# A change to a kernel

A Trainium2 kernel in Tile. Each change is traced through the code before it is run; then its result is given, and at the end why.

## The inputs

From the reference program:

~~~python
D_MODEL = 1024
BATCH = 1
SEQ = 512
DEPTH = 1
D_POOL = D_MODEL // 2
POOL_WINDOWS = (2, 4, 8, 16)
N_POOL_GROUPS = len(POOL_WINDOWS)
POOL_GROUP_DIM = D_POOL // N_POOL_GROUPS
V_HEAD_DIM = 64
N_HEADS = (D_MODEL // 2) // V_HEAD_DIM
D_ATTN = N_HEADS * V_HEAD_DIM
D_MIX = D_POOL + D_ATTN
QK_NOPE_DIM = 64
QK_ROPE_DIM = 32
QK_DIM = QK_NOPE_DIM + QK_ROPE_DIM
Q_LORA_RANK = D_MODEL // 4
KV_LORA_RANK = D_MODEL // 8
ROPE_THETA = 10000.0
Q_BLOCK = 128
D_IN_PROJ = D_POOL + Q_LORA_RANK + KV_LORA_RANK + QK_ROPE_DIM
N_EXPERTS = 32
TOP_K = 4
D_EXPERT = D_MODEL
SWIGLU_ALPHA = 1.702
SWIGLU_LIMIT = 7.0
MOE_BLOCK = 128
RMS_EPS = 1e-6
H_A = 4
DK_A = 128
DV_A = 128
W_A = H_A * DV_A
CONV_W = 4
CHUNK = 64
H_B = 4
R_KV = 128
DV_B = 128
W_B = H_B * DV_B
H_IDX = 8
D_IDX = 64
TOPK_MAX = 256
N_BUCKETS = 32
MAX_EXACT = 16
MAX_DIST = 128
EPS = 1e-6
SPLITS = (3 * W_A, W_A, H_A, H_A, H_B * R_KV, R_KV, W_B, H_IDX * D_IDX, D_IDX, H_IDX)
D_IN = 3792
def setup_inputs(seed=0):
    out = dict(first_inputs(seed))
    for name, value in second_inputs(seed + 1).items():
        if name != "x":
            out[name + "_2"] = value
    return out
def setup_inputs(seed=0):
    import zlib
    import numpy as np
    out = dict(_drawn_inputs(seed))
    spreads = {}
    factors = {'b_gate_up': 8.0,
     'b_down': 8.0,
     'b_ada_2': 4.433,
     'g_gdn_2': 14.35,
     'g_kv_2': 8.0,
     'rel_bias_2': 2.917,
     'g_post_2': 3.882}
    for name, (base, spread) in spreads.items():
        noise = np.random.default_rng([zlib.crc32(name.encode()), seed]).standard_normal(out[name].shape)
        drawn = base * np.exp(spread * noise) if base else spread * noise
        out[name] = __import__('jax').numpy.asarray(drawn.astype(out[name].dtype))
    for name, factor in factors.items():
        out[name] = (out[name] * factor).astype(out[name].dtype)
    return out
~~~

## The kernel

This version passes the check below. Parts that the changes do not touch are left out, as marked.

~~~python
import math
from contextlib import ExitStack
import ml_dtypes
import numpy as np
import concourse.bass as bass
import concourse.tile as tile
from concourse import mybir
F32 = mybir.dt.float32
BF = mybir.dt.bfloat16
I32 = mybir.dt.int32
F32R = mybir.dt.float32r
U32 = mybir.dt.uint32
# ... lines 13 to 17 left out
NEXP = 32
MAGIC = 12582912.0
_COLS = {}
# ... lines 21 to 25 left out
for _n, _w in (("ident", 128), ("g_attn", 8), ("tri", 128), ("cmask", 128), ("iota", 128), ("invrow", 16), ("invcol", 1),
               ("sgncol", 1), ("poolfix", 64), ("pcol", 1), ("pcol4", 1), ("jcol", 1), ("dumr", 1), ("sel", 128), ("grp", 4), ("kadd", 1), ("caps", 32), ("eye4", 32),
# ... lines 28 to 63 left out
def _const_cols():
    c = {}
    p = np.arange(128)
    c["ident"] = np.eye(128)
    c["tri"] = (p[:, None] < p[None, :]).astype(np.float32)
    c["cmask"] = np.where(p[None, :] <= p[:, None], 0.0, NEG)
    c["iota"] = np.broadcast_to(p[None, :], (128, 128))
# ... lines 71 to 79 left out
    c["pcol"] = p[:, None]
# ... lines 81 to 89 left out
def layout(inputs):
    f = lambda n: np.asarray(inputs[n])
    col = lambda a: np.ascontiguousarray(np.asarray(a).reshape(-1, 128).T)
    pk = _const_cols()
    pk["g_attn"] = col(f("g_attn_norm"))
    pk["g_q_a"] = col(f("g_q_a"))
    pk["g_kv_a"] = col(f("g_kv_a"))
    pk["b_pool"] = col(f("b_pool"))
    pk["pool_scale"] = col(f("pool_scale"))
    pk["g_out_pool"] = col(f("g_out_pool"))
    pk["g_out_attn"] = col(f("g_out_attn"))
    pk["g_ffn"] = col(f("g_ffn_norm"))
    pk["c"] = col(f("c_2"))
    pk["b_ada"] = col(f("b_ada_2"))[:, :16]
    pk["g_pre"] = col(f("g_pre_2"))
    cpk = np.zeros((128, _NCOL), np.float32)
    for n, (o, w) in _COLS.items():
        cpk[:, o:o + w] = pk[n]
    pk2 = _const_cols2()
    pk2["conv"] = np.ascontiguousarray(f("conv_w_2")[0].reshape(4, 12, 128).transpose(2, 1, 0)).reshape(128, 48)
    pk2["dtb"] = np.broadcast_to(f("dt_bias_2"), (128, 4))
    pk2["alog"] = np.broadcast_to(f("a_log_2"), (128, 4))
    pk2["g_gdn"] = col(f("g_gdn_2"))
    pk2["g_kv"] = col(f("g_kv_2"))
    pk2["g_kvr"] = np.broadcast_to(f("g_kv_2"), (128, 128))
    cp2 = np.concatenate([pk2[n] for n in _COL2], -1)
    kc = lambda w: np.ascontiguousarray(w.reshape(-1, 128, w.shape[-1]).transpose(1, 0, 2))
    w_in = kc(f("w_in")[0])
# ... lines 118 to 134 left out
    d = {
# ... lines 136 to 147 left out
        "w_s": np.concatenate([kc(wq2).reshape(128, 2048), wkv2,
                               f("w_pool")[0].transpose(1, 0, 2).reshape(128, 512)], -1),
        "w_out": kc(f("w_out")[0]),
        "w_router": kc(f("w_router")[0]),
# ... lines 152 to 162 left out
def expert_plan():
# ... lines 164 to 166 left out
    while any(pools.values()):
        want = 4 if pe < 0 else 2
        pick = min((n for n in pools if pools[n]), key=lambda n: (abs(n - want), -len(pools[n])))
# ... lines 170 to 174 left out
def build(tc, ia, out, dbg=None):
    nc = tc.nc
    ctx = ExitStack()
    V, A, G, T, S = nc.vector, nc.scalar, nc.gpsimd, nc.tensor, nc.sync
    mul, add, sub, mx, mn = ALU.mult, ALU.add, ALU.subtract, ALU.max, ALU.min
    def dump(name, src):
        if dbg is not None and name in dbg:
            S.dma_start(dbg[name], src)
    def bcast(ap, n=128):
        return bass.AP(tensor=ap.tensor, offset=ap.offset, ap=[[0, n], *list(ap.ap)[1:]])
    with ctx:
        cp = ctx.enter_context(tc.tile_pool(name="cp", bufs=1))
# ... lines 187 to 189 left out
        mid = vctx.enter_context(tc.tile_pool(name="mid", bufs=1))
# ... lines 191 to 200 left out
        C = lambda n: cpk[:, _COLS[n][0]:_COLS[n][0] + _COLS[n][1]]
        ident = C("ident")
# ... lines 203 to 206 left out
        trib = cp.tile([128, 128], BF, name="trib")
        onesb = cp.tile([128, 128], BF, name="onesb")
        ones = cp.tile([128, 128], F32, name="ones")
        V.memset(ones, 1.0)
        V.memset(onesb, 1.0)
        def rstd(o, m):
            G.tensor_tensor(o, m, mhalf[:, :o.shape[-1]], op=ALU.pow)
        modT = cp.tile([128, 2, 8], F32, name="modT")
        gpost = cp.tile([128, 1024], F32, name="gpost")
        Gp = mid.tile([128, 4, 32], F32, name="Gp")
        Rk = mid.tile([128, 4, 32], F32, name="Rk")
        R = mid.tile([128, 4, 32, 6], BF, name="R")
# ... lines 219 to 224 stand in the diff
        order, caps = expert_plan()
        chunks = [(i, q) for i in range(32) for q in range(6)]
        loaded, regs = {}, {}
        rings = {"w": wr, "x": xw, "v": vr, "u": ur, "z": zr}
        def load_chunk(k, eng=S):
            i, q = chunks[k]
            key = PAT[(k - 1) % 9] if k else "z"
            load_q(i, q, which(i, eng), key, eng)
        def which(i, eng=S):
            if i < 2:
                return slice(i, i + 1)
            if (i, eng) not in regs:
                s = order[i]
                regs[i, eng] = eng.value_load(perm[0:1, s:s + 1], min_val=0, max_val=31)
            return bass.ds(regs[i, eng], 1)
        def load_q(i, q, e, key, eng=S):
            w = rings[key].tile([128, 4096], F32, name="ew", tag=key)
# ... lines 242 to 249 left out
        hgs = [mid.tile([128, 1024], F32, name="hg0")]
        G.memset(hgs[0], 0.0)
        iyg = {k: [mid.tile([128, 4], dt, name=f"{k}{j}") for j in range(4)] for k, dt in (("iy", I32), ("gt", F32))}
        def prep_a(i, pool, bank, gates=None):
            s = order[i]
            rows_of(i, i, caps[s], lambda t: R[:, t, s, :], lambda t: Rk[:, t, s:s + 1], pool, bank, gates)
        def rows_of(i, turn, ng, cols, place, pool, bank, gates=None):
            n = 32 * ng
            oh = pool.tile([128, 4, 128], BF, name="oh", bufs=1 if i == 0 else 2)
            for t in range(4):
                V.tensor_scalar(oh[:, t, :n], C("iota")[:, :n], place(t), None, op0=ALU.is_equal)
            p = bank()
# ... lines 262 to 274 left out
            if gates:
                gates()
                p = bank()
# ... lines 278 to 280 left out
            V.tensor_scalar(rw[:n, 2:3], rw[:n, 2:3], C("dumr")[:n], None, op0=add)
            V.scalar_tensor_tensor(rw[:n, 0:1], sl[:n, 5:6], C("pcol4")[:n], rw[:n, 2:3], op0=mul, op1=add)
# ... lines 283 to 285 left out
            for c in range(2):
                V.tensor_scalar(rx[:n, c], C("grp")[:n], rw[:n, c:c + 1], None, op0=mul)
            ST[i] = dict(ng=ng, n=n, hg=hg, rx=rx, turn=turn)
        def prep_r(i, bank):
            st = ST[i]
            n, ng = st["n"], st["ng"]
            p = bank()
            T.matmul(p[:, :8], C("sel")[:n], st["rx"][:n].rearrange("p c g -> p (c g)"), start=True, stop=True)
            pv = p[:, :8].rearrange("p (c g) -> p g c", c=2)[:, :ng]
            iy, gt = iyg["iy"][st["turn"] % 4], iyg["gt"][st["turn"] % 4]
            V.tensor_scalar(iy[:, :ng], pv[:, :, 0], C("jcol"), None, op0=add)
            V.tensor_copy(gt[:, :ng], pv[:, :, 1])
            st.update(iy=iy, gt=gt)
# ... lines 299 to 308 left out
        with tc.tile_pool(name="t1", bufs=1) as tp, tc.tile_pool(name="ps1", bufs=1, space=PSUM) as ps:
            k4 = lambda name: tp.tile([128, 1024], F32, name=name, tag="k4", bufs=3)
            t2k = lambda name: tp.tile([128, 512], F32, name=name, tag="s2k", bufs=4)
            pmm = lambda name="pmm": ps.tile([128, 512], F32, name=name, tag="mm", bufs=3)
            ptp = lambda: ps.tile([128, 4, 128], F32, name="ptp", tag="tp", bufs=3)
# ... lines 314 to 325 left out
            posb = t2k("posb").bitcast(I32)
# ... lines 327 to 364 left out
            def norm_x(t):
                m, r = ssq[:, t:t + 1], rr[:, t:t + 1]
                A.activation(sq, x_t[t], AF.Square, scale=1 / 32.0, accum_out=m)
# ... lines 368 to 370 left out
            def trans_x(t):
                for hf in range(2):
                    p = ptp()
                    for c in range(4):
                        T.transpose(p[:, c], x_t[t][:, 128 * (4 * hf + c):128 * (4 * hf + c) + 128], ident)
                    V.tensor_tensor(hT[:, 4 * hf:4 * hf + 4, 128 * t:128 * t + 128], p,
                                    C("g_attn")[:, 4 * hf:4 * hf + 4, None].to_broadcast([128, 4, 128]), op=mul)
            kr = tp.tile([128, 4, 32], F32, name="kr", tag="sa")
            kro = tp.tile([128, 4, 32], F32, name="kro", tag="sb")
            krt = tp.tile([128, 4, 16], F32, name="krt")
            krx = latb[:, 1536:2048].rearrange("p (t a b) -> p t a b", t=4, a=4)
            def latent(t):
                p = pmm()
# ... lines 384 to 386 left out
                A.activation(sq[:, :256], p[:, :256], AF.Square, scale=1 / 16.0, accum_out=ms[:, 0:1])
                A.activation(sq[:, :128], p[:, 256:384], AF.Square, scale=128 ** -0.5, accum_out=ms[:, 1:2])
                V.tensor_scalar(ms, ms, EPS, None, op0=add)
                rstd(ms, ms)
                A.activation(kr[:, t], p[:, 384:416], AF.Copy)
                V.tensor_scalar(lat[t][:, :256], p[:, :256], ms[:, 0:1], None, op0=mul)
                V.tensor_scalar(lat[t][:, 256:], p[:, 256:384], ms[:, 1:2], None, op0=mul)
            def trans_lat(t):
                p = ptp()
                for c in range(3):
                    T.transpose(p[:, c], lat[t][:, 128 * c:128 * c + 128], ident)
                sl = slice(128 * t, 128 * t + 128)
                A.activation(qnT[:, 0, sl], p[:, 0], AF.Copy, scale=C("g_q_a")[:, 0:1])
                A.activation(qnT[:, 1, sl], p[:, 1], AF.Copy, scale=C("g_q_a")[:, 1:2])
                V.tensor_scalar(kvT[:, sl], p[:, 2], C("g_kv_a"), None, op0=mul)
# ... lines 402 to 407 left out
            def rope_1():
# ... lines 409 to 411 left out
                V.tensor_scalar(ang[:, :512], ang[:, :512], C("invcol"), None, op0=mul)
                V.tensor_tensor(ang[:, 512:].rearrange("p (t i) -> p t i", t=4),
                                posf[:, :, None].to_broadcast([128, 4, 16]),
                                C("invrow")[:, None, :].to_broadcast([128, 4, 16]), op=mul)
                V.tensor_scalar(kk, ang, 1.0 / (2 * math.pi), MAGIC, op0=mul, op1=add)
                V.tensor_scalar(kk, kk, MAGIC, None, op0=sub)
# ... lines 418 to 425 left out
            def rope_2():
# ... lines 427 to 430 left out
                for i, o in ((0, 64), (1, 0)):
                    V.tensor_scalar(tab[i][o:o + 32], cs[o:o + 32, :512], SCL, None, op0=mul)
                    V.tensor_scalar(tab[i][o + 32:o + 64], sn[o + 32:o + 64, :512], C("sgncol")[o + 32:o + 64], SCL,
                                    op0=mul, op1=mul)
            def rope_k():
                V.tensor_tensor(kro[:, :, :16], kr[:, :, :16], cst, op=mul)
                V.tensor_tensor(krt, kr[:, :, 16:], snt, op=mul)
                V.tensor_tensor(kro[:, :, :16], kro[:, :, :16], krt, op=sub)
# ... lines 439 to 441 left out
                V.tensor_copy(krx, kro[:, :, None, :].to_broadcast([128, 4, 4, 32]))
            def trans_k():
                p = ptp()
                for t in range(4):
                    T.transpose(p[:, t], krx[:, t].rearrange("p a b -> p (a b)"), ident)
                V.tensor_copy(krT.rearrange("p (t s) -> p t s", t=4), p)
            def bias_rows():
# ... lines 449 to 451 left out
                for hf in range(2):
                    p = pmm()
                    T.matmul(p[:4, :320], boh[:, 640:644], boh[:, 320 * hf:320 * hf + 320], start=True, stop=True)
                    A.activation(frs[:, 320 * hf:320 * hf + 320], p[:4, :320], AF.Copy)
# ... lines 456 to 461 left out
            def bias_flip(h):
                b = tbr.pop(h)
                for k in range(2):
                    p = pmm()
# ... lines 466 to 473 left out
            def feat(g):
# ... lines 475 to 478 left out
                A.activation(u[:, 16:], p, AF.Copy)
# ... lines 480 to 486 left out
                G.tensor_tensor(src[:, 16:32], src[:, 16:32], C("poolfix")[:, 16 * g:16 * g + 16], op=mul)
                srcs[g] = src
            def diff(g):
                u = up[g]
                V.scalar_tensor_tensor(u[:, 16:], srcs[g][:, 16:], 2.0 ** -(g + 1), u[:, 16:], op0=mul, op1=sub)
            def pool(g):
                p = pmm()
                T.matmul(p, wpool[:, g], up[g][:, 16:], start=True, stop=True)
                q = t2k("sqp")
                A.activation(q, p, AF.Square, scale=C("pool_scale")[:, g:g + 1], bias=bps[:, g:g + 1])
                V.tensor_scalar(mix[0][:, g], p, C("b_pool")[:, g:g + 1], gsc[:, g:g + 1], op0=add, op1=mul)
                return q
            def pool_sum(g, q):
                for t in range(4):
                    T.matmul(pst[:, t:t + 1], q[:, 128 * t:128 * t + 128], ones[:, 0:1],
                             start=(g == 3 and t == 0), stop=False, skip_group_check=True)
# ... lines 503 to 509 left out
            def mod_begin():
                A.activation(sc, C("c"), AF.Tanh, scale=0.5)
                V.tensor_scalar(sc, sc, 0.5, 0.5, op0=mul, op1=add)
                V.tensor_tensor(sc, sc, C("c"), op=mul)
# ... lines 514 to 525 left out
            def mod_sum():
                pm = pmm()
                for i in range(16):
                    T.matmul(pm[:, i:i + 1], macc[:, 128 * i:128 * i + 128], ones[:, 0:1], start=i == 0,
                             stop=i == 15, skip_group_check=True)
                modf = modT.rearrange("p a b -> p (a b)")
                V.tensor_tensor(modf, pm[:, :16], C("b_ada"), op=add)
                V.scalar_tensor_tensor(modT[:, 1], modT[:, 1], 1.0, C("g_pre"), op0=add, op1=mul)
                for hf in range(2):
                    sl = slice(512 * hf, 512 * hf + 512)
                    p = pmm()
# ... lines 537 to 544 left out
            def keys(i):
                p = pmm()
                T.matmul(p, wkv[:, 128 * i:128 * i + 128], kvT, start=True, stop=True)
                A.activation(KT[0:64, 2 * i], p[0:64], AF.Copy)
                A.activation(KT[64:128, 2 * i + 1], p[64:128], AF.Copy)
                V.tensor_copy(KT[64:128, 2 * i], krT[64:128])
                V.tensor_copy(KT[0:64, 2 * i + 1], krT[0:64])
            def query(h):
                p = pmm()
# ... lines 554 to 556 left out
            def value(t):
                p = pmm()
                T.matmul(p, kvT[:, 128 * t:128 * t + 128], wkv[:, 512:], start=True, stop=True)
                A.activation(vv[:, t], p, AF.Copy)
            norms, sct = {}, {}
            def scores(n):
                h, i = divmod(n, 4)
                w = 128 * (i + 1)
                p = pmm()
# ... lines 566 to 570 left out
            def expo(n, p, st, w):
                e = t2k("pe")
                A.activation(e[:, :w], p[:, :w], AF.Exp, bias=st[:, 0:1], accum_out=st[:, 1:2])
# ... lines 574 to 579 left out
            def trans(n):
                h, i = divmod(n, 4)
                e = sct.pop(n)
                p = ptp()
                for j in range(i + 1):
                    T.transpose(p[:, j], e[:, 128 * j:128 * j + 128], ident)
                A.activation(pts[:, h % 2, :i + 1, 128 * i:128 * i + 128], p[:, :i + 1], AF.Copy)
            def pv(pr):
# ... lines 588 to 592 left out
                A.activation(mix[0][:, 4 + pr], p, AF.Copy, scale=C("g_out_attn")[:, pr:pr + 1])
                q = t2k("sqa")
                A.activation(q, p, AF.Square)
                return q
            def pv_sum(q):
                for t in range(4):
                    T.matmul(pst[:, 4 + t:5 + t], q[:, 128 * t:128 * t + 128], ones[:, 0:1],
                             start=False, stop=False, skip_group_check=True)
# ... lines 601 to 621 left out
            V.tensor_copy(identb, ident)
            V.tensor_copy(cmaskb, C("cmask"))
            V.tensor_copy(trib, C("tri"))
            V.tensor_tensor(bps, C("b_pool"), C("pool_scale"), op=mul)
            V.tensor_tensor(gsc, C("g_out_pool"), C("pool_scale"), op=mul)
            p4 = tp.tile([128, 1], F32, name="p4")
            V.tensor_scalar(p4, C("pcol"), 4.0, None, op0=mul)
# ... lines 629 to 639 left out
            V.tensor_copy(R[:, :, :, 0], p4[:, :, None].to_broadcast([128, 4, 32]))
            for t in range(4):
                V.memset(R[:, t, :, 1], 512.0 * t - 2048.0)
            V.memset(R[:, :, :, 5], 1.0)
# ... lines 644 to 708 left out
                    load_chunk(1)
            for k in (2, 4, 5, 3, 0):
                load_chunk(k)
            rp = tp.tile([128, 8], F32, name="rp")
            V.tensor_scalar(rp, pst, 1 / 512.0, EPS, op0=mul, op1=add)
            rpo = tp.tile([128, 8], F32, name="rpo")
            rstd(rpo[:, :4], rp[:, :4])
            rstd(rpo[:, 4:], rp[:, 4:])
            rr2 = tp.tile([128, 4], F32, name="rr2")
            V.tensor_tensor(wrt, wrt, C("g_ffn")[:, :, None].to_broadcast([128, 8, 32]), op=mul)
# ... lines 719 to 725 stand in the diff
            tv = tp.tile([128, 4, 8], F32, name="tv")
            ntv = tp.tile([128, 4], F32, name="ntv")
            def out_part(t, part):
                pp = [pmm() for _ in range(2)]
                for c in range(4):
                    for hf in range(2):
                        T.matmul(pp[hf], mix[0][:, 4 * part + c, 128 * t:128 * t + 128], wout[part][:, c, 512 * hf:512 * hf + 512],
                                 start=c == 0, stop=c == 3)
                for hf in range(2):
                    o = x1[t][:, 512 * hf:512 * hf + 512]
                    V.scalar_tensor_tensor(o, pp[hf], rpo[:, 4 * part + t:4 * part + t + 1], o, op0=mul, op1=add)
            def finish(t):
                m = rr2[:, t:t + 1]
                A.activation(sq, x1[t], AF.Square, scale=1 / 32.0, accum_out=m)
# ... lines 740 to 747 left out
            def trans_x1(t):
                xTs[t] = k4("xT").rearrange("p (c s) -> p c s", c=8)
                for hf in range(2):
                    p = ptp()
                    for c in range(4):
                        T.transpose(p[:, c], x1[t][:, 128 * (4 * hf + c):128 * (4 * hf + c) + 128], ident)
                    if t == 3 and hf:
                        V.tensor_copy(xTs[t][:, 4 * hf:4 * hf + 4], p)
                    else:
                        A.activation(xTs[t][:, 4 * hf:4 * hf + 4], p, AF.Copy)
            def route(t):
                xT = xTs.pop(t)
                for c in range(8):
                    T.matmul(pl[:, t], xT[:, c], wrt[:, c], start=c == 0, stop=c == 7, skip_group_check=True)
                V.scalar_tensor_tensor(lg[:, t], pl[:, t], rr2[:, t:t + 1], brt, op0=mul, op1=add)
                V.max(tv[:, t], lg[:, t])
                V.tensor_copy(top[:, t, 0:4], tv[:, t, 0:4])
                V.match_replace(rep[:, t], top[:, t], lg[:, t], -3.0e38)
                V.tensor_scalar(msk[:, t], rep[:, t], -1.0e38, None, op0=ALU.is_lt)
                V.tensor_scalar(ntv[:, t:t + 1], tv[:, t, 0:1], -1.0, None, op0=mul)
                A.activation(ex[:, t], lg[:, t], AF.Exp, bias=ntv[:, t:t + 1])
            def count(t):
                T.matmul(pc[:32, :1], msk[:, t], onesb[:, 0:1], start=t == 0, stop=t == 3, skip_group_check=True)
# ... lines 771 to 785 left out
                if t:
                    route(t - 1)
            count(2)
            route(3)
            count(3)
            pk0 = pmm()
            T.matmul(pk0[:, :4], trib, msk[:, :, 0], start=True, stop=False)
            for t in range(3):
                T.matmul(pk0[:, t + 1:4], onesb, msk[:, t, 0:1].to_broadcast([128, 3 - t]), start=False, stop=t == 2)
# ... lines 795 to 801 stand in the diff
                V.scalar_tensor_tensor(ex, rep, -1.0e38, ex, op0=ALU.is_lt, op1=mul)
                V.tensor_reduce(gs, ex, axis=mybir.AxisListType.X, op=add)
# ... lines 804 to 854 stand in the diff
            if dbg is not None and "hd" in dbg:
                S.dma_start(dbg["hd"], hdram[:512])
        with tc.tile_pool(name="mo", bufs=1) as mp, \
                tc.tile_pool(name="ps2", bufs=1, space=PSUM) as ps:
            nload = [10]
            def more(n):
                while nload[0] < min(n, len(chunks)):
                    load_chunk(nload[0])
                    nload[0] += 1
            hgs.append(mp.tile([128, 1024], F32, name="hg1"))
            A.activation(hgs[1], C("pcol").to_broadcast([128, 1024]), AF.Copy, scale=0.0)
            pix = lambda: ps.tile([128, 512], F32, name="pix", tag="ix", bufs=1)
            spacer = mp.tile([1, 1], F32, name="spacer")
            turn = [0, 1]
            bank = lambda name: ps.tile([128, 512], F32, name=name, tag="a", bufs=5)
            bank2 = lambda name: ps.tile([128, 512], F32, name=name, tag="b", bufs=2)
            pieces = {}
            def cut():
                zt = zr.tile([128, 4096], F32, name="zt", tag="z")
                o = 0
                for key, n, width in (("gu", 2, 512), ("ac", 3, 256), ("aT", 4, 256), ("ysb", 4, 256)):
                    pieces[key] = [zt[:, o + width * k:o + width * k + width] for k in range(n)]
                    o += n * width
            def slot(key):
                pieces[key].append(pieces[key].pop(0))
                return pieces[key][-1]
            def bias(i):
                r = turn[1] % 2
                turn[1] += 1
                e = bass.ds(regs["o"], 1) if i == "o" else which(i)
                S.dma_start(bsrc[r:128:32, 0:2], ia["b_gu"][e, :].rearrange("o (h j m) -> (o j) h m", h=2, j=4))
                S.dma_start(bsrc[r:128:32, 2], ia["b_dn"][e, :].rearrange("o (j m) -> (o j) m", j=4))
                BS[i] = r
            def prep_b(i, hf):
                st = ST[i]
                n = st["n"]
                if hf == 0:
                    st["hT"] = mp.tile([128, 8, 128], F32, name="hT2", bufs=2)
                p = bank2("pht").rearrange("p (c n) -> p c n", c=4)
                for c in range(4):
                    c8 = 4 * hf + c
                    T.transpose(p[:, c, :n], st["hg"][:n, 128 * c8:128 * c8 + 128], ident[:n, :n])
                V.tensor_tensor(st["hT"][:, 4 * hf:4 * hf + 4, :n], p[:, :, :n],
                                C("g_ffn")[:, 4 * hf:4 * hf + 4, None].to_broadcast([128, 4, n]), op=mul)
                if hf:
                    st["bb"] = mp.tile([128, 3, 256], F32, name="bb", bufs=2)
                    V.stream_shuffle(st["bb"].rearrange("p h m -> p (h m)"), bsrc.rearrange("p h m -> p (h m)"),
                                     [BS.pop(i)] * 32)
            def gate_up(i, g, kc, p):
                st = ST[i]
                w = loaded[i, kc // 2].rearrange("p (k h j m) -> p k h j m", k=2, h=2, j=4)
                for j in range(4):
                    T.matmul(p[32 * j:32 * j + 32], st["hT"][:, kc, 32 * g:32 * g + 32], w[:, kc % 2, :, j],
                             start=kc == 0, stop=kc == 7)
            def act(i, g, p):
# ... lines 910 to 913 left out
                sg = mp.tile([128, 256], F32, name="sg", bufs=2)
# ... lines 915 to 920 left out
            def act_t(a):
                p = bank2("pat")[:, :256].rearrange("p (h n) -> p h n", h=2)
                for h in range(2):
                    T.transpose(p[:, h], a[:, 128 * h:128 * h + 128], ident)
                aT = slot("aT").rearrange("p (h n) -> p h n", h=2)
                A.activation(aT, p, AF.Copy)
# ... lines 927 to 946 left out
            def beyond():
                cn = mp.tile([128, 32], F32, name="cn")
                us = mp.tile([128, 2, 32], F32, name="us")
                ue = mp.tile([128, 32], F32, name="ue")
                un = mp.tile([128, 32], F32, name="un")
                EE = mp.tile([128, 4, 32], F32, name="EE")
                nu = mp.tile([1, 1], I32, name="nu")
                p = ps.tile([128, 512], F32, name="pix", tag="ix", bufs=1)
                for t in range(4):
                    T.matmul(p[:, :32], onesb, mkb[:, t], start=t == 0, stop=t == 3)
                V.tensor_tensor(cn, p[:, :32], C("caps"), op=sub)
                V.tensor_scalar(cn, cn, 0.0, 15.5, op0=mx, op1=add)
                V.tensor_scalar(un, cn, 1 / 32.0, MAGIC, op0=mul, op1=add)
                V.tensor_scalar(un, un, MAGIC, None, op0=sub)
                V.tensor_copy(us[:, 0], un)
                for k in range(5):
                    a, b = us[:, k % 2], us[:, (k + 1) % 2]
                    V.tensor_copy(b, a)
                    V.tensor_tensor(b[:, 2 ** k:], a[:, 2 ** k:], a[:, :32 - 2 ** k], op=add)
                V.tensor_copy(ue, us[:, 1])
                V.tensor_tensor(un, ue, un, op=sub)
                V.tensor_copy(nu, ue[:1, 31:32])
                ep = mp.tile([128, 4, 32], F32, name="ep")
                V.tensor_tensor(EE, Rk, C("caps")[:, None, :].to_broadcast([128, 4, 32]), op=sub)
                V.tensor_scalar(ep, EE, 0.0, -1.0e6, op0=ALU.is_lt, op1=mul)
# ... lines 972 to 982 stand in the diff
                if i == NEXP - 2:
                    un, ue, nu, EE = beyond()
                pg = [bank("pgu") for _ in range(ng)]
                for kc in range(4):
                    for g in range(ng):
                        gate_up(i, g, kc, pg[g])
                    if kc == 1:
# ... lines 990 to 1000 stand in the diff
                seq = [(g, h) for g in range(ng) for h in range(2)]
                if i == 0 and ng > 1:
                    seq = [(0, 0), (1, 0), (0, 1), *((g, 0) for g in range(2, ng)), *((g, 1) for g in range(1, ng))]
# ... lines 1004 to 1010 stand in the diff
                        if kc == 6 and g:
# ... lines 1012 to 1021 stand in the diff
                            if h == 0 and g == ng - 1:
                                aTs.append(act_t(acts[-1]))
                            down(i, g, aTs[g], ps_[g], range(4 * h, 4 * h + 4))
                        more(14 + h)
                else:
                    for g in range(ng):
                        last = g == ng - 2
                        down(i, g, aTs[g], p_ := bank("pdn")[:, :256], range(5))
                        if last:
# ... lines 1031 to 1036 left out
            with tc.For_i(0, nunits, 1):
                z = mp.tile([128, 4, 32], F32, name="z")
                ea = mp.tile([128, 4, 32], F32, name="ea")
                zs = mp.tile([128, 4, 2], F32, name="zs")
# ... lines 1041 to 1045 left out
                V.tensor_tensor(z, ea, Gp, op=mul)
                V.tensor_reduce(zs[:, :, 1], z, axis=mybir.AxisListType.X, op=add)
                rv = mp.tile([128, 4, 6], BF, name="rv")
                gv = mp.tile([128, 4], F32, name="gv")
                V.tensor_copy(rv, R[:, :, 0, :])
                V.tensor_copy(rv[:, :, 2], zs[:, :, 1])
                V.tensor_tensor(gv, zs[:, :, 1], rv[:, :, 2], op=sub)
                V.tensor_copy(rv[:, :, 3], gv)
                V.tensor_tensor(rv[:, :, 4], gv, rv[:, :, 3], op=sub)
                ev = mp.tile([1, 2, 32], F32, name="ev")
                ef = mp.tile([1, 1], F32, name="ef")
                ei = mp.tile([1, 1], I32, name="ei")
                V.tensor_scalar(ev[:, 0], un[:1], 0.0, None, op0=ALU.is_le)
                V.scalar_tensor_tensor(ev[:, 1], ue[:1], 0.0, ev[:, 0], op0=ALU.is_gt, op1=mul)
                V.tensor_tensor(ev[:, 0], ev[:, 1], permf, op=mul)
# ... lines 1061 to 1064 left out
                rows_of("o", 0, 1, lambda t: rv[:, t], lambda t: zs[:, t, 0:1], mp, pix)
                prep_r("o", pix)
                bias("o")
                prep_b("o", 0)
                prep_b("o", 1)
                pg = bank("pgu")
                for q in range(6):
                    load_q("o", q, e, "u")
                    if q < 4:
                        gate_up("o", 0, 2 * q, pg)
                        gate_up("o", 0, 2 * q + 1, pg)
                down("o", 0, act_t(act("o", 0, pg)), bank("pdn")[:, :256], range(8))
# ... lines 1077 to 1082 left out
        with tc.tile_pool(name="t2", bufs=1) as tp, tc.tile_pool(name="ps3", bufs=1, space=PSUM) as ps:
            f32 = lambda name, shape, tag=None, bufs=1: tp.tile([128, *shape], F32, name=name, tag=tag or name, bufs=bufs)
            mm = lambda: ps.tile([128, 512], F32, name="pmm", tag="mm", bufs=2)
# ... lines 1086 to 1090 left out
                def matmul(o, lhsT, rhs, **kw):
                    n = int(np.prod(rhs.shape[1:]))
                    clock[0] += max(0.1, n * (1 if rhs.dtype in (BF, F32R) else 4) / 2400.0)
                    return T.matmul(o, lhsT, rhs, **kw)
                @staticmethod
                def transpose(o, i, d):
                    clock[0] += 0.107
                    return T.transpose(o, i, d)
# ... lines 1099 to 1123 left out
            t2k = lambda name, shape=(512,): f32(name, list(shape), "k2", 5)
# ... lines 1125 to 1151 left out
            def keeps():
                for t in range(4):
                    yield 10.0
                    A.activation(xg[t], xg[t], AF.Copy, scale=ssq[:, t, 2:3])
                    S.dma_start(x3d[128 * t:128 * t + 128], xg[t])
            pts = {}
            def trans_x(t, xn):
                pts[t] = [q4(), q4()]
                for hf in range(2):
                    for c in range(4):
                        T.transpose(pts[t][hf][:, c], xn[:, 128 * (4 * hf + c):128 * (4 * hf + c) + 128], ident)
            def mods_x(t):
                for c in range(4):
                    for hf in range(2):
                        c8 = 4 * hf + c
                        o, p = hf_[t][:, c8], pts[t][hf][:, c]
                        if hf:
                            A.activation(o, p, AF.Identity, scale=modT[:, 1, c8:c8 + 1], bias=modT[:, 0, c8:c8 + 1])
                        else:
                            V.tensor_scalar(o, p, modT[:, 1, c8:c8 + 1], modT[:, 0, c8:c8 + 1], op0=mul, op1=add)
            def small(t):
# ... lines 1173 to 1175 left out
                A.activation(sp[:, t], p[:, :208], AF.Copy)
            def parts(t):
                ts = slice(128 * t, 128 * t + 128)
                A.activation(h2h[:, :, ts], hf_[t], AF.Copy)
                V.tensor_tensor(h2l[:, :, ts], hf_[t], h2h[:, :, ts], op=sub)
            def sums_a(t):
                A.activation(junk2, xt[t], AF.Square, scale=1 / 32.0, accum_out=ssq[:, t, 0:1])
                v8 = lambda a_: a_.rearrange("p (a n) -> p a n", a=8)
                V.tensor_tensor(v8(xg[t]), v8(xt[t]), gfin, op=mul)
                A.activation(junk2, xg[t], AF.Square, scale=1 / 32.0, accum_out=ssq[:, t, 1:2])
# ... lines 1186 to 1198 left out
            def split(n):
# ... lines 1200 to 1205 left out
                V.tensor_tensor(lo, wv, hi, op=sub)
# ... lines 1207 to 1241 left out
            def columns():
# ... lines 1243 to 1249 left out
                for t in range(4):
                    A.activation(junk()[:, :128], sp[:, t, 8:136], AF.Square, scale=128 ** -0.5, accum_out=mc[:, t:t + 1])
# ... lines 1252 to 1255 left out
                for t in range(4):
                    E.transpose(p[:, t], flat(ikd[:, t]), ident)
                V.tensor_copy(ikT, flat(p))
                done.add("ik")
                V.tensor_tensor(ck, sp[:, :, 8:136], mc[:, :, None].to_broadcast([128, 4, 128]), op=mul)
# ... lines 1261 to 1425 left out
            def delta(hf):
# ... lines 1427 to 1472 left out
                for which in range(2):
                    for a, h in enumerate(hs):
                        p = q4()
                        row, cl, mk, rhs = ((RA, CA, mab, kT[h]), (RQ, RA, mqb, qg[:, h]))[which]
                        E.matmul(p, identb, mk[:, None, :].to_broadcast([128, 4, 128]), start=True, stop=False,
                                 skip_group_check=True)
                        for t in range(4):
                            E.matmul(p[:, t], row[:, t, h:h + 1].to_broadcast([128, 128]), ident, start=False, stop=True,
                                     skip_group_check=True)
# ... lines 1482 to 1567 left out
            def scan():
                St = f32("St", [4, 128])
                vns = [x.rearrange("p (h n) -> p h n", h=4) for x in (pta[:, 1536:], pe1k[:, 512:])]
                po = None
                for c in range(8):
# ... lines 1573 to 1575 left out
                    if r == 0:
                        if t > 1:
                            yield after(f"o{t - 2}")
                        po = ps.tile([128, 4, 128], F32, name="po", tag="po", bufs=2)
# ... lines 1580 to 1599 left out
                    for h in range(4):
                        E.matmul(po[rs, h], aT[rs, h, t, r:r + 64], vn[rs, h], start=c == 0 and h == 0, stop=True,
                                 skip_group_check=True)
# ... lines 1603 to 1606 left out
            def scan_out():
                for t in range(4):
                    yield after(f"po{t}")
                    po = outs[t]
# ... lines 1611 to 1686 left out
            def output():
                for t in range(4):
# ... lines 1689 to 1691 left out
                        pp = [flat(ps.tile([128, 4, 128], F32, name="po", tag="po", bufs=2)) for _ in range(2)]
# ... lines 1693 to 1701 left out
                    for hf in range(2):
                        A.activation(junk()[:, :512], pp[hf], AF.Square, scale=1 / 32.0,
                                     accum_out=m2[:, hf:hf + 1])
# ... lines 1705 to 1730 left out
~~~

## The check

Each version is built for the chip and then run in the instruction-level simulator with its race detector on. The run must end, and the outputs must be finite and agree with the reference within bounds. A version can fail by a data race, a semaphore race, a deadlock, NaN or inf, wrong values, a read of memory that it has not written, or a refusal by the build. The simulator fills memory that was never written with NaN and refuses most reads of bytes that still belong to an earlier tile. Tile gives a tile its slot at its first write; tiles of one tag take their slots in the order in which the code first writes them, while other ready work may be reordered; a deadlock over slots is found when the kernel is built. The race detector takes semaphore waits and drains, with what follows from them, as order. Queue order serves between TensorE's matmuls and transposes, except in the row-tile case below; on another engine it does not order a compute instruction's write after an earlier compute instruction's read, whatever the distance. It also counts as data races, when nothing orders them, two engines on one PSUM bank and 32-partition quadrant, reads included; two matmuls from different row tiles of one tiling mode into one bank and quadrant; and two Pool instructions in which different Q7 cores both read or both write the same 16 partitions, the cores being counted from each operand's start partition. A wait on an engine's compute instruction covers its earlier compute instructions. Most reads of SBUF or PSUM bytes last written under another tensor's name are refused, padding included.

## Change 1, to the kernel above

~~~diff
--- before.py
+++ after.py
@@ -219,6 +219,8 @@
         mkb = mid.tile([128, 4, 32], BF, name="mkb")
         permf = mid.tile([1, 32], F32, name="permf")
         perm = mid.tile([1, 32], I32, name="perm")
+        gd = mid.tile([128, 4, 32], F32, name="gd")
+        key = mid.tile([32, 1], F32, name="key")
         bsrc = mid.tile([128, 3, 256], F32, name="bsrc")
         G.memset(bsrc, 0.0)
         PAT = ("x", "v", "v", "u", "u", "w", "w", "v", "x")
@@ -719,7 +721,7 @@
             pl = ps.tile([128, 4, 32], F32, name="pl", tag="sm", bufs=1)
             pc = ps.tile([128, 512], F32, name="pc", tag="pv", bufs=1)
             small4 = lambda name, n, dt=F32, tag=None: tp.tile([128, 4, n], dt, name=name, tag=tag or name)
-            lg, rep, ex, gd = (small4(n, 32, tag=g) for n, g in (("lg", "sa"), ("rep", "sb"), ("ex", "ex"), ("gd", "gd")))
+            lg, rep, ex = (small4(n, 32, tag=g) for n, g in (("lg", "sa"), ("rep", "sb"), ("ex", "ex")))
             msk = small4("msk", 32, BF)
             top = small4("top", 8)
             V.memset(top, 3.0e38)
@@ -795,7 +797,7 @@
             V.scalar_tensor_tensor(Rk[:, :, 0], pk0[:, :4], 1.0, msk[:, :, 0], op0=add, op1=mul)
             V.tensor_scalar(Rk[:, :, 0], Rk[:, :, 0], -1.0, None, op0=add)
             gs = tp.tile([128, 4], F32, name="gs")
-            gr = small4("gr", 32)
+            gr = small4("gr", 1)
             def gates_0():
                 load_chunk(8, G)
                 load_chunk(9, G)
@@ -804,51 +806,14 @@
                 V.reciprocal(gs, gs)
                 V.tensor_tensor(gd, ex, gs[:, :, None].to_broadcast([128, 4, 32]), op=mul)
                 V.tensor_copy(R[:, :, 0, 2], gd[:, :, 0])
-                V.tensor_tensor(gr[:, :, 0], gd[:, :, 0], R[:, :, 0, 2], op=sub)
-                V.tensor_copy(R[:, :, 0, 3], gr[:, :, 0])
-                V.tensor_tensor(R[:, :, 0, 4], gr[:, :, 0], R[:, :, 0, 3], op=sub)
+                V.tensor_tensor(gr, gd[:, :, 0:1], R[:, :, 0:1, 2], op=sub)
+                V.tensor_copy(R[:, :, 0:1, 3], gr)
+                V.tensor_tensor(R[:, :, 0:1, 4], gr, R[:, :, 0:1, 3], op=sub)
             prep_a(0, tp, pmm, gates_0)
-            key = tp.tile([32, 1], F32, name="key")
             V.scalar_tensor_tensor(key, pc[:32, :1], 32.0, C("kadd")[:32], op0=mul, op1=add)
-            pk = pmm()
-            T.matmul(pk[:32, :32], key.to_broadcast([32, 32]), ident[:32, :32], start=True, stop=True)
-            pg = ptp()
-            for t in range(4):
-                T.transpose(pg[:32, t], gd[:, t], ident)
-            gT = t2k("gT")[:32]
-            A.activation(gT, pg[:32].rearrange("p t s -> p (t s)"), AF.Copy)
-            rkj = tp.tile([32, 32], F32, name="rkj")
-            rke = tp.tile([32, 1], F32, name="rke")
-            V.tensor_scalar(rkj, pk[:32, :32], key, None, op0=ALU.is_gt, op1=add, accum_out=rke)
-            P = tp.tile([32, 32], F32, name="P")
-            V.tensor_scalar(P, C("iota")[:32, :32], rke, None, op0=ALU.is_equal)
-            pq = pmm()
-            T.matmul(pq[:1, 128:160], C("pcol")[:32], P, start=True, stop=True)
-            V.tensor_copy(permf, pq[:1, 128:160])
-            V.tensor_copy(perm, permf)
-            pq = pmm()
-            for t in range(4):
-                T.matmul(pq[:, 32 * t:32 * t + 32], gT[:, 128 * t:128 * t + 128], P, start=t == 0, stop=True,
-                         skip_group_check=True)
-            V.tensor_copy(Gp, pq[:, :128].rearrange("p (t e) -> p t e", t=4))
-            V.tensor_scalar(mkb, Gp, 0.0, None, op0=ALU.is_gt)
-            pk2 = pmm()
-            T.matmul(pk2[:, :128], trib, mkb.rearrange("p t e -> p (t e)"), start=True, stop=False)
-            for t in range(3):
-                T.matmul(pk2[:, 32 * (t + 1):128].rearrange("p (t e) -> p t e", e=32), onesb,
-                         mkb[:, t, None, :].to_broadcast([128, 3 - t, 32]), start=False, stop=t == 2)
-            V.tensor_copy(R[:, :, :, 2], Gp)
             prep_r(0, pmm)
-            V.scalar_tensor_tensor(Rk, pk2[:, :128].rearrange("p (t e) -> p t e", t=4), 1.0, mkb, op0=add, op1=mul)
-            V.tensor_scalar(Rk, Rk, -1.0, None, op0=add)
-            V.tensor_tensor(gr, Gp, R[:, :, :, 2], op=sub)
-            V.tensor_copy(R[:, :, :, 3], gr)
-            V.tensor_tensor(R[:, :, :, 4], gr, R[:, :, :, 3], op=sub)
             dump("modT", modT)
             dump("gpost", gpost)
-            dump("Gp", Gp)
-            dump("Rk", Rk)
-            dump("perm", perm)
             dump("mix", mix[0])
             dump("lg", lg)
             dump("gd", gd)
@@ -972,11 +937,47 @@
                 V.tensor_tensor(EE, EE, ep, op=add)
                 V.scalar_tensor_tensor(EE, un[:, None, :].to_broadcast([128, 4, 32]), 32.0, EE, op0=mul, op1=add)
                 return un, ue, nu, EE
-            prep_a(1, mp, pix)
+            def places_1():
+                pk = pix()
+                T.matmul(pk[:32, :32], key.to_broadcast([32, 32]), ident[:32, :32], start=True, stop=True)
+                pg = bank("pgT").rearrange("p (t s) -> p t s", t=4)
+                for t in range(4):
+                    T.transpose(pg[:32, t], gd[:, t], ident)
+                gT = mp.tile([32, 512], F32, name="gT")
+                A.activation(gT, pg[:32].rearrange("p t s -> p (t s)"), AF.Copy)
+                rkj = mp.tile([32, 32], F32, name="rkj")
+                rke = mp.tile([32, 1], F32, name="rke")
+                V.tensor_scalar(rkj, pk[:32, :32], key, None, op0=ALU.is_gt, op1=add, accum_out=rke)
+                P = mp.tile([32, 32], F32, name="P")
+                V.tensor_scalar(P, C("iota")[:32, :32], rke, None, op0=ALU.is_equal)
+                return gT, P
+            def places_2(gT, P):
+                pq = pix()
+                T.matmul(pq[:1, 128:160], C("pcol")[:32], P, start=True, stop=True)
+                for t in range(4):
+                    T.matmul(pq[:, 32 * t:32 * t + 32], gT[:, 128 * t:128 * t + 128], P, start=False, stop=True,
+                             skip_group_check=True)
+                V.tensor_copy(permf, pq[:1, 128:160])
+                V.tensor_copy(perm, permf)
+                V.tensor_copy(Gp, pq[:, :128].rearrange("p (t e) -> p t e", t=4))
+                V.tensor_scalar(mkb, Gp, 0.0, None, op0=ALU.is_gt)
+            def places_3():
+                pk2 = pix()
+                T.matmul(pk2[:, :128], trib, mkb.rearrange("p t e -> p (t e)"), start=True, stop=False)
+                for t in range(3):
+                    T.matmul(pk2[:, 32 * (t + 1):128].rearrange("p (t e) -> p t e", e=32), onesb,
+                             mkb[:, t, None, :].to_broadcast([128, 3 - t, 32]), start=False, stop=t == 2)
+                V.scalar_tensor_tensor(Rk, pk2[:, :128].rearrange("p (t e) -> p t e", t=4), 1.0, mkb, op0=add, op1=mul)
+                V.tensor_scalar(Rk, Rk, -1.0, None, op0=add)
+                gr = mp.tile([128, 4, 32], F32, name="gr", tag="z")
+                V.tensor_copy(R[:, :, :, 2], Gp)
+                V.tensor_tensor(gr, Gp, R[:, :, :, 2], op=sub)
+                V.tensor_copy(R[:, :, :, 3], gr)
+                V.tensor_tensor(R[:, :, :, 4], gr, R[:, :, :, 3], op=sub)
+            bias(1)
+            gTP = places_1()
             prep_b(0, 0)
             prep_b(0, 1)
-            bias(1)
-            prep_r(1, pix)
             for i in range(NEXP):
                 ng = ST[i]["ng"]
                 more(6 * i + 9)
@@ -990,11 +991,13 @@
                         more(6 * i + 10)
                         if i == 0:
                             cut()
-                        if i + 2 < NEXP:
+                        elif i + 2 < NEXP:
                             prep_a(i + 2, mp, pix)
-                    if kc == 2 and i + 2 < NEXP:
+                    if i == 0:
+                        (lambda: places_2(*gTP), places_3, lambda: prep_a(1, mp, pix), lambda: prep_r(1, pix))[kc]()
+                    elif kc == 2 and i + 2 < NEXP:
                         prep_r(i + 2, pix)
-                    if kc == 3 and i + 1 < NEXP:
+                    elif kc == 3 and i + 1 < NEXP:
                         prep_b(i + 1, 0)
                 more(6 * i + 11)
                 acts, aTs = [], []
@@ -1004,7 +1007,7 @@
                 for n, (g, h) in enumerate(seq):
                     for kc in range(4 + 2 * h, 6 + 2 * h):
                         gate_up(i, g, kc, pg[g])
-                        if kc == 5 and g == 0 and i + 1 < NEXP:
+                        if kc == 5 and g == 0 and 0 < i < NEXP - 1:
                             prep_b(i + 1, 1)
                             if i + 2 < NEXP:
                                 bias(i + 2)
@@ -1012,10 +1015,15 @@
                             aTs.append(act_t(acts[g - 1]))
                     if i == 0 and (g, h) == (ng - 1, 0):
                         more(12)
+                        bias(2)
+                        prep_a(2, mp, pix)
                     if h:
                         acts.append(act(i, g, pg[g]))
                 more(6 * i + 13)
                 if i == 0:
+                    prep_r(2, pix)
+                    prep_b(1, 0)
+                    prep_b(1, 1)
                     ps_ = [bank("pdn")[:, :256] for _ in range(ng)]
                     for h in range(2):
                         for g in range(ng):
~~~

### Trace

1. The diff, hunk by hunk.
 - Setup: `gd` [128,4,32] and `key` [32,1] move into `mid`, out of `tp`.
 - Router setup: `gd` leaves the `small4` tuple.
 - `gr` shrinks to [128,4,1] in `tp`; `gates_0` uses `gd[:, :, 0:1]` and `R[:, :, 0:1, 2..4]`.
 - The rank, permutation, `Gp`, `mkb`, `Rk` and full `R` work leaves the `t1`/`ps1` phase; `key` and `prep_r(0, pmm)` stay there.
 - The same work returns in `mo`/`ps2` as `places_1`, `places_2`, `places_3`, on tag `ix` (one bank) and one bank of tag `a`. `bias(1)` and `places_1` precede `prep_b(0, *)`.
 - Expert 0's `kc` loop runs places_2, places_3, `prep_a(1)`, `prep_r(1)` at `kc` 0 to 3.
 - `prep_b(i+1, 1)` is skipped for i = 0; `bias(2)`, `prep_a(2)`, `prep_r(2)` and `prep_b(1, *)` are placed by hand.

2. Does `gd` have a writer before its new reader? `gates_0` writes it with `V.tensor_tensor(gd, ex, ...)`, and is passed to `prep_a(0, tp, pmm, gates_0)`, where `if gates: gates()` runs it. `places_1` transposes `gd[:, t]` later. `mid` was already shared by both phases (`Gp`, `Rk`, `R` live there), so the name and bytes persist. `key` is written by the `scalar_tensor_tensor` from `pc` before `ps1` closes. Both are settled.

3. Shapes in `gates_0`. `gr` is [128,4,1]; `gd[:, :, 0:1]` is [128,4,1]; `R[:, :, 0:1, 2]` drops the last axis and is [128,4,1]. All operands are in SBUF on VectorE. They agree.

4. Is `perm` ready for every register load? `which(i)` uses a static slice for i < 2. `nload` starts at 10; at i = 0 `more(9)` and `more(10)` load nothing, `more(11)` loads chunk 10 and `more(12)` chunk 11, both with chunk index // 6 = 1, so static. `more(13)` loads chunk 12, expert 2, after `places_2` wrote `perm`. `bias(2)` also comes after `places_2`. Tile derives the waits from these accesses.

5. The bias rows. `turn[1]` starts at 1, so `bias(1)` takes r = 1 and `bias(2)` takes r = 0. Expert 0's presumed row is read by `prep_b(0, 1)`, which is traced before `bias(2)`. `prep_b(1, 1)` pops `BS[1]` after `bias(1)`. The initial `BS[0]` is in a left-out line.

6. PSUM slots. `ix` 1 + `a` 5 + `b` 2 = 8 banks. `pgT` takes one `a` bank; its only reader is the copy to `gT`, traced at once, so the slot frees before a sixth `a` tile. The `ix` tiles come in the order `pk`, `pq`, `pk2`, then those of the prep calls, each read before the next is written. No slot cycle shows in this order.

7. Expert 0's order: `prep_a(1)` at `kc` 2 reads `R` and `Rk` from `places_3` at `kc` 1; `prep_r(1)` at `kc` 3; `prep_a(2)` at (ng-1, 0); `prep_r(2)`; `prep_b(1, 0)`, `prep_b(1, 1)`; then `down`. At i = 1, `prep_a(3)` onward use the old pattern. `prep_b(1, *)` runs after the gather of expert 1, and `prep_a(2)`'s refill of the older row buffer comes after `prep_b(0, 1)` has read it. These orders hold.

8. The accumulation flags in `places_2`. Before, `pq` was two tiles: the permutation row had its own, and the gate product used `start=t == 0`, so the first 128-partition matmul cleared the bits. Now there is one tile:
 `T.matmul(pq[:1, 128:160], C("pcol")[:32], P, start=True, stop=True)`
 then four with `start=False` into `pq[:, 32 * t:32 * t + 32]`.
 The only start matmul has M = 1, since `pcol` is one column wide. The Trainium skill's page "PSUM — Partial Sum Buffer" says that a first matmul clears the written bits over the whole 2 KiB bank, but only in the 32-partition quadrants it writes: ⌈1/32⌉·32 = 32 partitions, 0 to 31. For partitions 32 to 127 nothing in this tile clears the bits.

9. What state do quadrants 1 to 3 have? The tile before it in `ix` is `pk`, `T.matmul(pk[:32, :32], ..., start=True)`: M = 32, quadrant 0 again. So the first two uses of that bank in `ps2` leave partitions 32 to 127 as `ps1` left them. `ps1` held mm 3 + tp 3 + sm 1 + pv 1 = 8 banks, so `ix` lands on a bank that phase used.

10. Are bits set there in columns 0 to 127? Which of the eight banks is unknown. An `mm` bank that last held `prep_r(0)` has columns 0 to 7 set over all quadrants (M = 128, `p[:, :8]`). One that last held a 512-column product has all set. A `tp` bank last held four fp32 transposes of 128 columns; the page says an fp32 transpose sets bits. The `sm` bank held `pl`, whose last group (t = 3) sets columns 96 to 127. The `pv` bank's `pc[:32, :1]` touches quadrant 0 only and leaves older bits in the others; that older use is left out. In each case with printed evidence some columns below 128 are set.

11. The consequence. With four disjoint column blocks, each `start=False` matmul adds to the stale number wherever the bit is set in partitions 32 to 127: Gp = gT·P + old contents. These are finite products of the earlier phase (latents, logits, row indices), so NaN is not expected. `V.tensor_scalar(mkb, Gp, 0.0, None, op0=ALU.is_gt)` then marks wrong token–expert pairs; `Rk` counts them, and `R` columns 2 to 4 carry the wrong gates. Experts 1 to 31 gather wrong rows with wrong weights. `perm` comes from quadrant 0, columns 128 to 160, and stays right, so no wild expert index arises.

12. Could it surface otherwise first? The VectorE reads of `pq` touch bytes the matmuls wrote under this name, so refusal needs the accumulate itself to count as a read of the earlier tile; that is the main alternative. A build refusal is less likely. The bits raise no error of their own.

13. `places_3`. `pk2[:, :128]` has `start=True` and M = 128, so it clears all four quadrants; the later `start=False` matmuls add to columns it wrote. Sound. The `gr` tile shares tag `z` with the loop's `z`, of the same shape, written later. No fault.

14. Weighing. Buffers, orders and slots hold. The missing clear in quadrants 1 to 3 is met on every schedule, since TensorE order and the single `ix` bank fix it. The forecast is finite but wrong gates for tokens in partitions 32 to 127, hence wrong outputs, with a refusal as a stale read second.

Verdict before the run: it gives wrong values (chance of passing: 8 in 100).

### Result

The version read memory that it had not written, or went out of bounds.

~~~text
RuntimeError: Attempt to read data for psum tensor pix_1546 (id: 157) accessed memory that's potentially conflicting with
  - pl_1177 (line 721, 
~~~

## Trying a fix

Steps 8 and 9 found this fault, and step 12 the refusal: `pix_1546` is likely `pq`, laid on the bank of `pl_1177`, made at line 721. The cut message omits the access. Clearing all quadrants once, by the first gate product, is what the repair supplies.

~~~diff
--- before.py
+++ after.py
@@ -954,8 +954,8 @@
             def places_2(gT, P):
                 pq = pix()
-                T.matmul(pq[:1, 128:160], C("pcol")[:32], P, start=True, stop=True)
                 for t in range(4):
-                    T.matmul(pq[:, 32 * t:32 * t + 32], gT[:, 128 * t:128 * t + 128], P, start=False, stop=True,
+                    T.matmul(pq[:, 32 * t:32 * t + 32], gT[:, 128 * t:128 * t + 128], P, start=t == 0, stop=True,
                              skip_group_check=True)
+                T.matmul(pq[:1, 128:160], C("pcol")[:32], P, start=False, stop=True, skip_group_check=True)
                 V.tensor_copy(permf, pq[:1, 128:160])
                 V.tensor_copy(perm, permf)
~~~

The gate product for t = 0 has M = 128, so its start clears the bank's bits in all four quadrants. The other three products and the permutation row, on disjoint columns, then overwrite instead of adding to `pl`. No tile or byte is added. The remaining risk is a second fault hidden behind this refusal, in the hand-placed order of expert 0 or in left-out lines; the printed orders look sound. Chance of passing: 83 in 100.

The patched version passed the check.

The run confirms that the clear removes the refusal; it does not single out the matmul that was refused, and the patched version was not run on a chip. The patch cures the fault and keeps the move. It gives up the permutation row's place before the gate products, so that row now follows matmuls that need `gT`. Two tiles again, with `start=t == 0` on the gate products as before the change, would be another way.

## Why change 1 failed

The deciding rule is the Trainium skill's PSUM page: a start clears written bits only in the bank and quadrants it writes, and a set bit makes a later matmul accumulate. The refusal of another tile's bytes is the checker's. Before the change, the gate products had their own tile, whose `start=t == 0` covered 128 partitions. By that page a chip would add stale sums into `Gp` without an error (not run).

The trace in hindsight. Steps 8 to 11 found the cause; step 14 named the wrong symptom. Step 12 asked whether "the accumulate itself" would "count as a read of the earlier tile" and left that second. Adding needs the old value, so the refusal comes at the matmul, before any output exists to compare.

Step 10 is right about the `sm` bank: it named only `pl`'s "last group (t = 3)", columns 96 to 127. Each group of `pl[:, t]` covers all four quadrants at its start, so a later group's clear removes the earlier groups' bits, though `pl` owns bytes in all 128 columns. The refused matmul is then likely the fourth gate product, which writes those columns. The words "In each case" in step 10 overlook the same clear for a `tp` bank: if each of its four transposes starts with a clear, only the last one's columns, 384 to 511, stay set. Step 12's words "the VectorE reads of `pq` touch bytes the matmuls wrote" are right, and the step rightly left the accumulate as the reader to decide. The patched version passed with the clear in place and those VectorE reads unchanged.

To carry over. When matmul groups are merged into one PSUM tile and one start flag is kept, compare the quadrants that the starting matmul writes with those of every `start=False` matmul; where a bit is left set over an earlier tile's bytes, the accumulate is itself a read of that tile, and this checker refuses it there.
